# A change to a kernel

A Trainium2 kernel in raw Bass. Each change is traced through the code before it is run; then its result is given, and at the end why.

## The inputs

From the reference program:

~~~python
D_MODEL = 1024
BATCH = 1
SEQ = 512
DEPTH = 1
GLA_HEADS = 4
GLA_DK = 128
GLA_DV = 256
GLA_GATE_RANK = 16
GLA_TAU = 16.0
GLA_CHUNK = 64
NSA_HEADS = 8
NSA_GROUPS = 2
NSA_REP = NSA_HEADS // NSA_GROUPS
NSA_DH = 64
NSA_CMP_LEN = 32
NSA_CMP_STRIDE = 16
NSA_SLC_LEN = 64
NSA_N_SEL = 16
NSA_WINDOW = 512
NSA_Q_BLOCK = 128
D_FF = 2816
RMS_EPS = 1e-6
NEG = -1e30
GLA_QK_W = GLA_HEADS * GLA_DK
GLA_V_W = GLA_HEADS * GLA_DV
NSA_Q_W = NSA_HEADS * NSA_DH
NSA_KV_W = NSA_GROUPS * NSA_DH
NSA_GATE_W = NSA_HEADS * 3
IN_SPLITS = (GLA_QK_W, GLA_QK_W, GLA_V_W, GLA_V_W, GLA_GATE_RANK,
             NSA_Q_W, NSA_KV_W, NSA_KV_W, NSA_KV_W, NSA_KV_W, NSA_KV_W, NSA_KV_W,
             NSA_GATE_W, D_MODEL, D_MODEL)
IN_WIDTH = 4 * GLA_QK_W // 2 + 2 * GLA_V_W + GLA_GATE_RANK + NSA_Q_W + 6 * NSA_KV_W + NSA_GATE_W + 2 * D_MODEL
GRID_W = 64
D_MIX = D_MODEL
D_CONV = D_MIX // 2
D_ATTN = D_MIX - D_CONV
HEAD_DIM = 64
N_HEADS = D_ATTN // HEAD_DIM
CONV_WIDTH = 31
def setup_inputs(seed=0):
    out = dict(first_inputs(seed))
    for name, value in second_inputs(seed + 1).items():
        if name != "x":
            out[name + "_2"] = value
    return out
def setup_inputs(seed=0):
    import zlib
    import numpy as np
    out = dict(_drawn_inputs(seed))
    spreads = {}
    factors = {'nsa_cmp_pe_k': 8.0,
     'norm1_g_2': 8.0,
     'q_norm_g_2': 8.0,
     'k_norm_g_2': 8.0,
     'rpb_2': 8.0,
     'dw_bias_2': 20.001,
     'conv_ln_g_2': 29.197,
     'conv_ln_b_2': 31.276,
     'norm2_g_2': 5.865}
    for name, (base, spread) in spreads.items():
        noise = np.random.default_rng([zlib.crc32(name.encode()), seed]).standard_normal(out[name].shape)
        drawn = base * np.exp(spread * noise) if base else spread * noise
        out[name] = jnp.asarray(drawn.astype(out[name].dtype))
    for name, factor in factors.items():
        out[name] = (out[name] * factor).astype(out[name].dtype)
    return out
~~~

## The kernel

This version passes the check below. Parts that the changes do not touch are left out, as marked.

~~~python
import functools
from contextlib import ExitStack
import numpy as np
import concourse.bass as bass
from concourse import mybir
ALU = mybir.AluOpType
ACT = mybir.ActivationFunctionType
F32 = mybir.dt.float32
F32R = mybir.dt.float32r
I32 = mybir.dt.int32
AX = mybir.AxisListType
P = 128
S = 512
# ... lines 14 to 20 left out
GH, DK, DV, RANK, TAU, CH = 4, 128, 256, 16, 16.0, 64
# ... lines 22 to 28 left out
GW, GR, NAC = 64, 8, 16
# ... lines 30 to 46 left out
NBANK = 4
class Phase:
    def __init__(self, name, nt, k, c0, t0, b0):
        self.name, self.nt, self.k, self.c0, self.t0, self.b0 = name, nt, k, c0, t0, b0
# ... lines 51 to 70 left out
PH, NCHUNK, NTILE, NBLOCK = plan()
# ... lines 72 to 86 left out
PV_COLS = [("g_mix_pre", KD), ("g_mix_post", KD), ("g_ffn_pre", KD), ("g_ffn_post", KD),
           ("g_norm1", KD), ("g_norm2", KD), ("b_alpha", GH), ("gla_g", DV // P),
# ... lines 89 to 126 left out
def grid_bias(rpb):
    out = np.full((QC, GR, 3, NH, KC, GR), NEG, np.float32)
    for pat, i in enumerate((0, 1, 3)):
        for c in range(QC):
            col = QC * i + c
            first = min(max(col - NAC // 2, 0), GW - NAC)
            k0, b0 = first - KEY_BASE[i], first - col + NAC - 1
# ... lines 134 to 136 left out
def two_blocks_kernel(nc, A):
    with ExitStack() as ctx:
# ... lines 139 to 141 left out
        def sem(name):
            if name not in sems:
                sems[name] = ctx.enter_context(nc.semaphore(name))
            return sems[name]
# ... lines 146 to 185 left out
        with ExitStack() as gla:
            bT = sb("bT", [P, GH, S], F32, gla)
# ... lines 188 to 195 left out
        with ExitStack() as nsa:
            sb("bT_kept", [P, GH, S], F32, nsa)
# ... lines 198 to 304 left out
        def in1_bank(t):
            return {4: 6, 5: 7, 6: 5, 7: 4}.get(t, t % NBANK)
        def gu1_bank(t):
            return {4: 6, 5: 7, 6: 5, 7: 4}.get(t, (PH["gu1"].t0 + t) % NBANK)
        block = ctx.enter_context(nc.Block())
        @block.sync
        def _(sp):
# ... lines 312 to 319 left out
            for p in PH.values():
# ... lines 321 to 344 left out
                with sp.Fori(1 if p.c0 == 0 else 0, n4) as it:
# ... lines 346 to 350 left out
            for kt in range(KD):
                sp.wait_ge(sem("bank_free"), NBANK + PH["dn2"].t0 + kt + 1)
# ... lines 353 to 355 left out
        def _(pool):
# ... lines 357 to 360 left out
            def lows(c0, c1):
                with pool.Fori(0, (c1 - c0) // 2) as it:
# ... lines 363 to 382 left out
            def head_root(h):
                pool.wait_ge(sem("gla_rs"), GH + h + 1)
# ... lines 385 to 397 left out
            for h in range(GH):
                low((m + 2 * h) % 2, m + 2 * h + 1)
                head_gated(h)
                if h < GH - 1:
                    low((m + 2 * h + 1) % 2, m + 2 * h + 2)
                    head_root(h + 1)
            pool.wait_ge(sem("gla_fin"), 2 * GH)
            lows(m + 2 * GH - 1, PH["gu1"].c0 + 2)
# ... lines 406 to 421 left out
        def _(act):
# ... lines 423 to 427 left out
                    act.wait_ge(sem("chunk_done"), used)
# ... lines 429 to 431 left out
                    act.wait_ge(sem("chunk_done"), it * p.nc4 + (p.c0 + j + 1))
# ... lines 433 to 436 left out
                act.wait_ge(sem("chunk_done"), it * p.nc4 + (p.c0 + j + 1))
# ... lines 438 to 441 left out
                act.wait_ge(sem("chunk_done"), it * per + (p.c0 + j + 1))
                act.activation(wH[:, s, :], raw[:, s, :], ACT.Copy).then_inc(sem("w_hi"), 1)
            def gemm(p, evict=None, mid=None, sums=None):
                def body(it, tiles, base, last=False, mid=None):
                    q = 0
                    for t in range(tiles):
                        while q < p.last_chunk(t):
                            if sums is not None and q == p.last_chunk(t) - 1:
                                act.wait_ge(sem("chunk_done"), it * p.nc4 + (p.c0 + q + 1))
                                square(sums * KD + t, lambda: B[(p.t0 + t) % NBANK][:], it)
# ... lines 452 to 458 left out
                if mid is not None:
                    body(0, 4, 0, mid=mid)
                    with act.Fori(1, n4) as it:
                        body(it, 4, 0)
                elif p.name == PHASES[-1][0]:
                    with act.Fori(0, n4 - 1) as it:
                        body(it, 4, 0)
                    body(n4 - 1, 4, 0, True)
                else:
                    with act.Fori(0, n4) as it:
# ... lines 469 to 482 left out
            def high_of_x(use, gain, ready=None, norm=None, beside=False, kts=range(KD)):
                for kt in kts:
# ... lines 485 to 488 left out
                    if beside:
                        square(norm * KD + kt, lambda: xT[:, kt, :])
                for kt in range(KD if norm is not None and not beside else 0):
# ... lines 492 to 519 left out
            high_of_first(4)
            high_of_first(5)
            def group(p, base, tiles=4):
                for q in range(tiles * p.nc4 // 4):
                    ahead(p, base * p.nc4 // 4 + q)
            p = PH["in1"]
            ahead(p, 0)
            squares_of_x(2, 4)
            high_of_first(6)
            high_of_first(7)
            squares_of_x(4, KD)
            ahead(p, 1)
            rsqrt(1, B[4][:], D, (sem("sum_ready"), 1))
            ahead(p, 2)
            load_constants(0)
            ahead(p, 3)
            load_constants(1)
            for j in range(4):
                ahead(p, 4 + j)
                if j == 1:
                    load_constants(2)
                if j == 2:
                    act.dma_start(w1k[:], A["w1k"].rearrange("p (l o) -> p l o", o=DH)).then_inc(sem("small_landed"), 16)
                if j == 3:
                    act.dma_start(w1v[:], A["w1v"].rearrange("p (l o) -> p l o", o=DH)).then_inc(sem("small_landed"), 16)
                    load_compression()
            with act.Fori(2, 3) as it:
                for j in range(4):
                    ahead(p, j, it)
            act.wait_ge(sem("gate_T"), 1)
            act.activation(gates[:], B[6][:].rearrange("p (t c) -> p t c", t=TT)[:, :, GATE_ROW:GATE_ROW + 3 * NH],
                           ACT.Sigmoid).then_inc(sem("gates_ready"), 1)
            group(p, 12)
            act.wait_ge(sem("cmp_hid"), 1)
            for i in range(2):
                act.activation(hid[:, i, :], B[7][:, i * 64:i * 64 + NCMP], ACT.Silu).then_inc(sem("hid_ready"), 1)
            act.preload_act_table_set("natural_log_exp_and_others")
            def high_of_keys(br):
                for g, rows in enumerate(group_rows):
                    for half in (rows, group_rows[1 - g]):
                        act.activation(KX[br, g, 0][half], KSRC[br][rows], ACT.Copy).then_inc(sem("keys_hi"), 1)
            def log_gate(h):
                act.wait_ge(sem("alpha_z"), h + 1)
                if h >= 2:
                    act.wait_ge(sem("b_ready"), h - 1)
                lnb = tmp[:, h % 2, :]
                act.activation(lnb, B[ALPHA_BANK[h]][:], ACT.Abs, bias=vec("b_alpha", h)).then_inc(sem("la_act"), 1)
                act.wait_ge(sem("la_act"), 3 * h + 1)
                act.activation(lnb, lnb, ACT.Exp, scale=-1.0).then_inc(sem("la_act"), 1)
                act.wait_ge(sem("la_act"), 3 * h + 2)
                act.activation(lnb, lnb, ACT.Ln, bias=1.0).then_inc(sem("la_act"), 1)
            log_gate(0)
            log_gate(1)
            group(p, 16, 2)
            act.wait_ge(sem("kin_ready"), 4)
            act.wait_ge(sem("v_S"), 2)
            high_of_keys(0)
            high_of_keys(1)
            group(p, 18, 2)
# ... lines 579 to 588 stand in the diff
                act.activation(ke[:], bh, ACT.Exp, scale=-1 / TAU).then_inc(sem("gla_exp"), 1)
                act.activation(dec[:], bT[:, bass.ds(h, 1), CH - 1::CH], ACT.Exp, scale=1 / TAU)\
                    .then_inc(sem("gla_exp"), 1)
# ... lines 592 to 597 stand in the diff
                ahead_beside(PH["r"], 0, h, 2)
                for e in range(2):
                    act.wait_ge(sem("gla_o"), h * 2 + (e + 1))
                    act.activation(sq[:, e, :], B[e][:], ACT.Square).then_inc(sem("gla_sq"), 1)
            def queries(r):
# ... lines 603 to 611 stand in the diff
            def root_of_heads():
                act.wait_ge(sem("gla_head"), GH + 1)
                for h in range(GH):
                    act.activation(rs4[h], bT[:, h, :], ACT.Ln).then_inc(sem("gla_rs"), 1)
                for h in range(GH):
                    act.wait_ge(sem("gla_rs"), h + 1)
                    act.activation(rs4[h], rs4[h], ACT.Exp, scale=-0.5).then_inc(sem("gla_rs"), 1)
                act.preload_act_table_set("exp_and_others")
            def tanh_of_r(n):
                act.wait_ge(sem("bank_free"), NBANK + PH["mgn"].t0)
                if n >= 2:
                    act.wait_ge(sem("r_silu"), n - 1)
                act.activation(tmp[:, n % 2, :], pj[:, GRR + n, :], ACT.Tanh, scale=0.5).then_inc(sem("r_tanh"), 1)
            def probabilities(r, j):
                k = r * (PER_R - 1) + j - 1
                done = maxima_before(r, j)
                for g in range(NG):
                    for u, (_, _, cols) in enumerate(windows(j)):
                        done += 1
                        act.wait_ge(sem("nsa_max"), done)
                        p = pS[:, k % 2, g, cols]
                        act.activation(p, p, ACT.Exp, scale=-1.0, bias=nmx[:, k % 2, u, g:g + 1],
                                       accum_out=rsum[:, k % 2, u, g:g + 1]).then_inc(sem("nsa_exp"), 1)
            def over_sums(r, j):
                k = r * (PER_R - 1) + j - 1
                act.wait_ge(sem("nsa_gsc"), k + 1)
                for g in range(NG):
                    for u, (_, _, cols) in enumerate(windows(j)):
                        p = pS[:, k % 2, g, cols]
                        act.activation(p, p, ACT.Copy, scale=gsc[:, k % 2, u, g:g + 1]).then_inc(sem("nsa_p"), 1)
            def heads_out(r):
                act.wait_ge(sem("nsa_pv"), (r + 1) * PER_R)
                act.activation(pj[:, NQ + r, :], B[OBANK[r % 2]][:], ACT.Copy).then_inc(sem("nsa_out"), 1)
            for s, (r, j) in enumerate(NSTEPS):
                if j == 0:
                    act.wait_ge(sem("cmp_sub"), r + 1)
                    act.activation(scS[:], scS[:], ACT.Exp, scale=2.0 ** -r).then_inc(sem("cmp_exp"), 1)
                else:
                    if j - 1 in M_DONE:
                        ahead_beside(PH["mgn"], M_DONE.index(j - 1), r, 4)
                    probabilities(r, j)
                if j == 0 and r:
                    ahead_beside(PH["mgn"], 3, r - 1, 4)
                if j:
                    over_sums(r, j)
                if (r, j) == (0, 0):
                    root_of_heads()
                for n in TANH_AT.get(s, ()):
                    tanh_of_r(n)
                if j == 2 and r:
                    heads_out(r - 1)
                if j == 3 and r < NR - 1:
                    queries(r + 1)
            act.wait_ge(sem("gla_fin"), 2 * GH)
            act.wait_ge(sem("og_room"), 1)
            for kt in range(KD):
                if kt == OG_ROOM:
                    act.wait_ge(sem("chunk_done"), PH["mgn"].c0 + 2 * KD)
                act.activation(aH[:, kt, :], pj[:, GRR + kt, :], ACT.Copy).then_inc(sem("og_hi"), 1)
            ahead_beside(PH["mgn"], 3, NR - 1, 4)
            heads_out(NR - 1)
            def gate(dst, tiles):
                act.wait_ge(sem("bank_free"), NBANK + PH["mgn"].t0 + tiles)
# ... lines 675 to 681 left out
            def high_mix(it, t):
                act.wait_ge(sem("pn_mix"), it * 4 + (t + 1))
                act.activation(aH[:, bass.ds(it * 4 + t, 1), :], B[(PH["pn"].t0 + t) % NBANK][:].unsqueeze(1), ACT.Copy)\
# ... lines 685 to 698 left out
            def swiglu(p, before, norm, by_k=False):
# ... lines 700 to 732 left out
                with act.Fori(2 if by_k else 1, p.nt // 4) as it:
# ... lines 734 to 745 left out
            def evicted(t):
                act.wait_ge(sem("bank_free"), NBANK + p.t0 + t + 1)
# ... lines 748 to 882 left out
            def square_and_high(t):
                square(n5 + 4 + t, lambda: xT[:, t, :], wait=(sem("bank_free"), NBANK + q.t0 + t + 1))
# ... lines 885 to 901 left out
        def _(pe):
            def tile_products(p, it, base, tiles, H, L, first=None, mid=None, turn=0, after=None, order=None, alone=None, idle=False):
                for t in range(tiles):
# ... lines 905 to 907 left out
                        pe.wait_ge(sem("bank_free"), it * 4 + (p.t0 + base + t + 1))
                    bank = B[(p.t0 + base + t) % NBANK] if alone is None else alone
                    for k in range(p.k):
# ... lines 911 to 915 left out
                        if first is not None and t == 0:
                            name, base_ = first if isinstance(first, tuple) else (first, 0)
# ... lines 918 to 925 left out
                            mm.then_inc(sem("chunk_done"), 1)
                        if after is not None and t == 0:
                            after(k)
            def gemm(p, H=aH, L=aL, first=None, mid=None, turn=0):
                n4 = p.nt // 4
                if first is not None:
                    tile_products(p, 0, 0, 4, H, L, first, mid, turn)
                with pe.Fori(0 if first is None else 1, n4) as it:
# ... lines 934 to 936 left out
            def beside(p, it, per, banks, units, ago):
                for u in units:
                    t, k = u // KD, u % KD
                    bank = B[banks[t % len(banks)]]
                    s = (p.c0 + t) % 2
                    if k == 0:
                        pe.wait_ge(sem("bank_free"), it * per + (NBANK + p.t0 + t - ago))
                        pe.wait_ge(sem("w_lo"), it * per + (p.c0 + t + 1))
                    hi, lo = wH[:, s, k * P:(k + 1) * P], wL[:, s, k * P:(k + 1) * P]
                    pe.matmul(bank[:], hi, aH[:, k, :], start=(k == 0), stop=False)
                    pe.matmul(bank[:], hi, aL[:, k, :], start=False, stop=False)
                    mm = pe.matmul(bank[:], lo, aH[:, k, :], start=False, stop=(k == KD - 1))
                    if k == KD - 1:
                        mm.then_inc(sem("chunk_done"), 1)
                return mm
# ... lines 952 to 977 left out
            def group(g, tiles=4, **kw):
                tile_products(p, 0, 4 * g, tiles, aH, aL, **kw)
            pe.wait_ge(sem("bank_free"), NBANK)
# ... lines 981 to 1000 left out
                    mm.then_inc(sem("chunk_done"), 1)
                if k == 5:
                    pe.wait_ge(sem("ones_landed"), 16)
                    total(KD, B[4])
            for t in range(4, 8):
                if t == 7:
                    pe.wait_ge(sem("bank_free"), NBANK + 1)
                tile_products(p, 0, t, 1, aH, aL, alone=B[in1_bank(t)], idle=True)
            group(2)
            pe.wait_ge(sem("ct_landed"), 48)
            pe.wait_ge(sem("bank_free"), NBANK + p.t0 + 8)
            for tile, bank, name in ((VST, B[4], "v_T"), (VWT, B[5], "v_T"), (MISC, B[6], "gate_T")):
                for t in range(TT):
                    mm = pe.transpose(bank[:, t * P:(t + 1) * P], pj[:, tile, t * P:(t + 1) * P], ident)
                mm.then_inc(sem(name), 1)
            for t in range(TT):
                mm = pe.transpose(B[7][:, t * P:(t + 1) * P], nr[:, t * P:(t + 1) * P], ident)
            mm.then_inc(sem("nr_T"), 1)
            def values_by_token(g):
                for k in range(KD):
                    q = p.c0 + 4 * g + k // 2
                    s, cols = q % 2, slice(k % 2 * S, (k % 2 + 1) * S)
                    if k % 2 == 0:
                        pe.wait_ge(sem("w_lo"), q + 1)
                    for t in range(TT):
                        if k == 0:
                            pe.wait_ge(sem("bank_free"), p.t0 + 4 * g + t + 1)
                        bank, tokens = B[(p.t0 + 4 * g + t) % NBANK], slice(t * P, (t + 1) * P)
                        pe.matmul(bank[:], aH[:, k, tokens], wH[:, s, cols], start=(k == 0), stop=False)
                        pe.matmul(bank[:], aL[:, k, tokens], wH[:, s, cols], start=False, stop=False)
                        mm = pe.matmul(bank[:], aH[:, k, tokens], wL[:, s, cols], start=False, stop=(k == KD - 1))
                    if k % 2:
                        mm.then_inc(sem("chunk_done"), 1)
            values_by_token(3)
            pe.wait_ge(sem("small_landed"), 16 * 5)
            pe.wait_ge(sem("kin_ready"), 4)
            pe.wait_ge(sem("v_root"), 1)
            for i, w1 in enumerate((w1k, w1v)):
                for l in range(CL):
                    for g in range(NG):
                        r = slice(g * DH, (g + 1) * DH)
                        mm = pe.matmul(B[7][r, i * 64:i * 64 + NCMP], w1[r, l, :], kin[i][r, l, :],
                                       start=(l == 0), stop=(l == CL - 1))
            mm.then_inc(sem("cmp_hid"), 1)
            def log_gate(h):
                pe.matmul(B[ALPHA_BANK[h]][:], wa2[:, h * DK:(h + 1) * DK], pj[0:RANK, MISC, :], start=True, stop=True)\
                    .then_inc(sem("alpha_z"), 1)
            pe.wait_ge(sem("v_S"), 2)
            log_gate(0)
            log_gate(1)
            values_by_token(4)
            pe.wait_ge(sem("hid_ready"), 2)
            pe.wait_ge(sem("gates_ready"), 1)
            pe.wait_ge(sem("b_ready"), 2)
            for g in range(NG):
                r = slice(g * DH, (g + 1) * DH)
                pe.matmul(B[6][r, 0:NCMP], w2k[r, :], hid[r, 0, :], start=True, stop=True)
                mm = pe.matmul(B[(7, 5)[g]][0:NCMP, 0:DH], hid[r, 1, :], w2v[r, :], start=True, stop=True)
            mm.then_inc(sem("cmp_kv"), 1)
            group(5)
            log_gate(2)
# ... lines 1062 to 1076 stand in the diff
                pe.wait_ge(sem("gla_qk"), h * 3 + 3)
                for t in range(TT):
                    mm = pe.transpose(B[4][:, t * P:(t + 1) * P], kd[:, t * P:(t + 1) * P], ident)
                mm.then_inc(sem("gla_kdT"), 1)
                for t in range(TT):
                    c = slice(t * P, (t + 1) * P)
                    mm = pe.matmul(B[5][:, c], ke[:, c], qe[:, c], start=True, stop=True)
                mm.then_inc(sem("gla_s"), 1)
# ... lines 1085 to 1090 stand in the diff
                              start=True, stop=True).then_inc(sem("gla_upd"), 1)
                gate_products()
                pe.wait_ge(sem("gla_att"), h + 1)
                pe.wait_ge(sem("gla_st"), h * (NCH - 1) + (NCH - 1))
                for e in range(2):
                    ec = slice(e * P, (e + 1) * P)
                    for t in range(TT):
                        pe.matmul(B[e][:, t * P:(t + 1) * P], vS[:, t, ec], attnT[:, t, :], start=True, stop=(t == 0),
                                  skip_group_check=True)
                        for c in (2 * t, 2 * t + 1):
                            if c:
                                cc = slice(c * CH, (c + 1) * CH)
                                mm = pe.matmul(B[e][:, cc], st[:, c - 1, ec], qe[:, cc], start=False, stop=True,
                                               skip_group_check=True)
                    mm.then_inc(sem("gla_o"), 1)
                gate_products()
# ... lines 1107 to 1112 stand in the diff
            def gate_products(n):
                for u in range(done[0], done[0] + n):
                    mm = beside(PH["mgn"], u // (4 * KD), 4, MBANK, (u % (4 * KD),), 1)
                    if u == 4 * KD * NR - sum(M_DRAIN) - 1:
                        mm.then_inc(sem("og_room"), 1)
                done[0] += n
            def scores(s, r, j):
                if j == 0:
                    pe.wait_ge(sem("nsa_qlo"), (r + 1) * NG)
                if s == 0:
                    pe.wait_ge(sem("keys_c"), 8)
                    pe.wait_ge(sem("keys_lo"), 8)
                if r + j:
                    pe.wait_ge(sem("nsa_max"), maxima_before(r, j))
                if j == 0:
                    for g in range(NG):
                        for i in range(TT):
                            mm = pe.matmul(B[SBANK[g]][:, i * 2 * NCP:(i + 1) * 2 * NCP], qst[:, r % 2, g, i * P:(i + 1) * P],
                                           kcx[:, g, :], start=True, stop=True)
                        mm.then_inc(sem("nsa_s"), 1)
                    return
                for g in range(NG):
                    for br, i, cols in windows(j):
                        for part in range(2):
                            mm = pe.matmul(B[SBANK[g]][:, cols], qst[:, r % 2, g, i * P:(i + 1) * P],
                                           KX[br, g, part][:, 0:(i + 1) * P], start=(part == 0), stop=(part == 1))
                    mm.then_inc(sem("nsa_s"), 1)
            def turned(r, j):
                if j == 0:
                    if r:
                        pe.wait_ge(sem("nsa_pTS"), r * T_OF_R)
                    pe.wait_ge(sem("cmp_p"), r + 1)
                    for i in range(TT):
                        mm = pe.transpose(B[TBANK[0]][0:NG * NCP, i * P:(i + 1) * P],
                                          scS[:, i, :, :].rearrange("p g n -> p (g n)"), ident)
                    mm.then_inc(sem("nsa_pT"), 1)
                    return
                k = r * (PER_R - 1) + j - 1
                pe.wait_ge(sem("nsa_pTS"), r * T_OF_R + 1 + (j - 1) * NG)
                for g in range(NG):
                    pe.wait_ge(sem("nsa_p"), heads_before(r, j) + (g + 1) * len(WINDOWS[j]))
                    for n in range(TT):
                        mm = pe.transpose(B[TBANK[g]][:, n * P:(n + 1) * P], pS[:, k % 2, g, n * P:(n + 1) * P], ident)
                    mm.then_inc(sem("nsa_pT"), 1)
            def values(r, j):
                out = B[OBANK[r % 2]]
                pe.wait_ge(sem("nsa_pTS"), r * T_OF_R + 1 + j * NG)
                if j == 0:
                    if r >= 2:
                        pe.wait_ge(sem("nsa_out"), r - 1)
                    pe.matmul(out[:], vcS[:], pT[0:NG * NCP, 0, :], start=True, stop=False,
                              skip_group_check=True).then_inc(sem("nsa_pv"), 1)
                    return
                for n, (br, i, kt) in enumerate(key_blocks(j)):
                    for g in range(NG):
                        mm = pe.matmul(out[rows[g], i * P:(i + 1) * P], vv[br][:, kt, rows[g]], pT[:, g, n * P:(n + 1) * P],
                                       start=False, stop=(br == 1 and kt == i), skip_group_check=True)
                mm.then_inc(sem("nsa_pv"), 1)
            pe.wait_ge(sem("bank_free"), NBANK + PH["mgn"].t0)
            for s in range(len(NSTEPS) + 2):
                if s == 0:
                    pe.wait_ge(sem("gla_raw"), GH)
# ... lines 1175 to 1177 left out
                elif s < len(NSTEPS):
                    scores(s, *NSTEPS[s])
                    if s == 1:
                        pe.wait_ge(sem("gla_head"), GH + 1)
# ... lines 1182 to 1190 left out
            gemm(PH["pg"], first="og_lo")
            pe.wait_ge(sem("on_lo"), KD // 2)
            gemm(PH["pn"], onH, onL)
            gemm(PH["out1"], first=("bank_free", NBANK + PH["pn"].t0))
# ... lines 1195 to 1207 left out
                        pe.wait_ge(sem("bank_free"), p.t0 + t + 1)
# ... lines 1209 to 1214 left out
                    mm.then_inc(sem("chunk_done"), 1)
            for t in range(4, 8):
                if t == 6:
                    pe.wait_ge(sem("bank_free"), NBANK + p.t0 + 1)
                tile_products(p, 0, t, 1, aH, aL, alone=B[gu1_bank(t)], idle=True,
                              after=(lambda k: total(3 * KD, B[5]) if k == 6 else None) if t == 4 else None)
            with pe.Fori(2, p.nt // 4) as it:
                tile_products(p, it, 0, 4, aH, aL)
            gemm(PH["dn1"], fH, fL, first=("ff_fL", 2))
# ... lines 1224 to 1259 left out
            def value_turns(pp, half):
                bank = B[6 if pp < 3 else 4]
                if half == 0:
                    pe.wait_ge(sem("bank_free"), NBANK + PH["in2"].t0 + IN2.index(("v", pp)) + 1)
# ... lines 1264 to 1312 left out
            bank0, bank1 = (B[(p.t0 + t) % NBANK] for t in range(2))
            s0, s1 = (p.c0 % 2, (p.c0 + 1) % 2)
            pe.wait_ge(sem("w_lo"), p.c0 + 1)
            pe.wait_ge(sem("bank_free"), p.t0 + 1)
# ... lines 1317 to 1332 left out
            pe.wait_ge(sem("bank_free"), p.t0 + 2)
# ... lines 1334 to 1336 left out
            low_products(range(KD - 3, KD)).then_inc(sem("chunk_done"), 1)
# ... lines 1338 to 1341 left out
            mm.then_inc(sem("chunk_done"), 1)
            for t in range(2, NT2):
                if t >= 4:
                    pe.wait_ge(sem("bank_free"), NBANK + p.t0 + max(t - 1, 1))
                pe.wait_ge(sem("w_lo"), p.c0 + t + 1)
                for k in range(KD):
# ... lines 1348 to 1368 left out
                    mm = block_product(B[(p.t0 + t) % NBANK if t < 4 else t % 2], (p.c0 + t) % 2, k, aH[:, k, :], aL[:, k, :], k == 0, k == KD - 1)
                mm.then_inc(sem("chunk_done"), 1)
            p = PH["out2"]
            seen = set()
            for n, (t, k) in enumerate(OUT2):
# ... lines 1374 to 1393 left out
                if t not in seen:
                    if t == 0:
                        pe.wait_ge(sem("bank_free"), NBANK + p.t0 - 1)
# ... lines 1397 to 1401 left out
                    if t == 3:
                        pe.wait_ge(sem("bank_free"), NBANK + p.t0)
# ... lines 1404 to 1427 left out
                    mm.then_inc(sem("chunk_done"), 1)
# ... lines 1429 to 1432 left out
            gemm(PH["gu2"], first="h4_lo", mid=lambda: total(5 * KD + 4 + KD, B[4]), turn=4)
            gemm(PH["dn2"], fH, fL, first=("ff_fL", KF + 2))
        @block.vector
        def _(dve):
# ... lines 1437 to 1442 left out
            dve.memset(nr[:, 0:1], 0.0).then_inc(sem("bank_free"), NBANK)
# ... lines 1444 to 1479 left out
            def evict(p, write, first=0, last=None):
                with dve.Fori(first, p.nt // 4 if last is None else last) as it:
                    for t in range(4):
                        dve.wait_ge(sem("chunk_done"), it * p.nc4 + (p.c0 + p.last_chunk(t)))
                        write(it, t, B[(p.t0 + t) % NBANK])
# ... lines 1485 to 1487 left out
                        .then_inc(sem("bank_free"), 1)
                return write
            def copy_and_square(p, dst, u):
# ... lines 1491 to 1493 left out
                        .then_inc(sem("bank_free"), 1)
                    add_square(u * KD + t, it)
                evict(p, write, 0, 1)
                for t in range(4, KD):
                    dve.wait_ge(sem("sq_ready"), u * KD + t + 1)
                    dve.tensor_copy(dst[:, t, :], B[(p.t0 + t) % NBANK][:]).then_inc(sem("bank_free"), 1)
# ... lines 1500 to 1525 left out
            def group(g, tiles=4, first=0):
                for t in range(4 * g + first, 4 * g + first + tiles):
                    dve.wait_ge(sem("chunk_done"), p.c0 + t + 1)
                    slot = t + IN1_FIRST if t < IN1_EARLY else t - IN1_EARLY
                    dve.tensor_tensor(pj[:, slot, :], B[(p.t0 + t) % NBANK][:], nr[:], ALU.mult)\
                        .then_inc(sem("bank_free"), 1)
            for t in range(8):
                dve.wait_ge(sem("chunk_done"), max(t + 1, 4))
                dve.tensor_tensor(pj[:, IN1_FIRST + t, :], B[in1_bank(t)][:], nr[:], ALU.mult).then_inc(sem("bank_free"), 1)
            dve.wait_ge(sem("bank_free"), NBANK + p.t0 + 8)
            for i, (tile, pe_name) in enumerate(((KCT, "pe_k"), (VCT, "pe_v"))):
                for a in range(CL // CST):
                    src = pj[:, tile, a * CST:a * CST + NCMP * CST].rearrange("p (n b) -> p b n", b=CST)
                    pos = pv[:, PV_AT[pe_name] + a * CST:PV_AT[pe_name] + (a + 1) * CST].unsqueeze(2)\
                        .to_broadcast([P, CST, NCMP])
                    dve.tensor_tensor(kin[i][:, a * CST:(a + 1) * CST, :], src, pos, ALU.add).then_inc(sem("kin_ready"), 1)
            group(2)
            dve.wait_ge(sem("v_T"), 2)
            dve.tensor_copy(vsS[:], B[4][:].rearrange("p (t c) -> p t c", t=TT)).then_inc(sem("v_S"), 1)
            dve.tensor_copy(vwS[:], B[5][:].rearrange("p (t c) -> p t c", t=TT)).then_inc(sem("v_S"), 1)
            dve.wait_ge(sem("nr_T"), 1)
            dve.tensor_copy(root, B[7][:].rearrange("p (t c) -> p t c", t=TT)[:, :, 0]).then_inc(sem("v_root"), 1)
            dve.wait_ge(sem("v_root"), 1)
            def values_by_token(g):
                dve.wait_ge(sem("chunk_done"), p.c0 + 4 * g + 4)
                for t in range(TT):
                    dve.tensor_scalar(v_by_token[:, t, (g - 3) * S:(g - 2) * S], B[(p.t0 + 4 * g + t) % NBANK][:], root[:, t:t + 1],
                                      None, ALU.mult).then_inc(sem("bank_free"), 1)
            values_by_token(3)
            dve.wait_ge(sem("ct_landed"), 48)
            def log_gate(h):
                dve.wait_ge(sem("la_act"), 3 * h + 3)
                link(dve.tensor_scalar(bT[:, h, :], B[ALPHA_BANK[h]][:], vec("b_alpha", h), 0.0, ALU.add, ALU.min))
                link(dve.tensor_tensor(bT[:, h, :], bT[:, h, :], tmp[:, h % 2, :], ALU.subtract))
                dve.tensor_tensor_scan(bT[:, h, :], cst("reset"), bT[:, h, :], 0.0, ALU.mult, ALU.add)\
                    .then_inc(sem("b_ready"), 1)
            log_gate(0)
            log_gate(1)
            dve.memset(attnT[:], 0.0).then_inc(sem("attn_zero"), 1)
            values_by_token(4)
            def low_of_keys(br):
                for g in (1, 0):
                    rows, other = group_rows[g], group_rows[1 - g]
                    dve.wait_ge(sem("keys_hi"), 4 * br + 4)
                    if g == 0:
                        dve.wait_ge(sem("keys_lo"), 4 * br + 2)
                    for half in (other, rows):
                        dve.tensor_tensor(KX[br, g, 1][half], KSRC[br][rows], KX[br, g, 0][rows].bitcast(F32), ALU.subtract)\
                            .then_inc(sem("keys_lo"), 1)
                        if g == 0 and half is other:
                            dve.wait_ge(sem("keys_lo"), 4 * br + 3)
            low_of_keys(0)
            link(dve.memset(kcT[:], 0.0))
            link(dve.memset(vcS[:], 0.0))
            dve.wait_ge(sem("cmp_kv"), 1)
            dve.tensor_copy(kcT[:, 0:NCMP], B[6][:, 0:NCMP]).then_inc(sem("cmp_out"), 1)
            for g in range(NG):
                dve.tensor_copy(vcS[g * NCP:g * NCP + NCMP, g * DH:(g + 1) * DH], B[(7, 5)[g]][0:NCMP, 0:DH])\
                    .then_inc(sem("cmp_out"), 1)
            dve.wait_ge(sem("cmp_out"), 1)
            for g, rows in enumerate(group_rows):
                for half in (rows, group_rows[1 - g]):
                    dve.tensor_copy(kcx[half, g, 0:NCP], kcT[rows, :]).then_inc(sem("keys_c"), 1)
                dve.wait_ge(sem("keys_c"), 4 * g + 2)
                for half in (rows, group_rows[1 - g]):
                    dve.tensor_tensor(kcx[half, g, NCP:], kcT[rows, :], kcx[rows, g, 0:NCP].bitcast(F32), ALU.subtract)\
                        .then_inc(sem("keys_c"), 1)
            group(5)
            log_gate(2)
# ... lines 1595 to 1611 stand in the diff
                    .then_inc(sem("gla_dif"), 1)
                dve.wait_ge(sem("gla_exp"), h * 4 + 3)
                dve.scalar_tensor_tensor(qe[:], pj[:, bass.ds(h + GQ, 1), :], DK ** -0.5, qe[:], ALU.mult, ALU.mult)\
                    .then_inc(sem("gla_qk"), 1)
# ... lines 1616 to 1621 stand in the diff
                                    B[5][:].rearrange("p (t c) -> p t c", t=TT)).then_inc(sem("gla_att"), 1)
                gate_tile(h, 0)
                for c in range(NCH - 1):
                    u = upd_bank(c)
                    dve.wait_ge(sem("gla_upd"), h * (NCH - 1) + min(NCH - 1, 4 * (c // 4) + 3 + c % 2))
                    if c == 0:
                        dve.tensor_copy(st[:, 0, :], u).then_inc(sem("gla_st"), 1)
                    else:
                        dve.wait_ge(sem("gla_st"), h * (NCH - 1) + c)
                        dve.scalar_tensor_tensor(st[:, c, :], st[:, c - 1, :], dec[:, c:c + 1], u, ALU.mult, ALU.add)\
                            .then_inc(sem("gla_st"), 1)
                dve.wait_ge(sem("gla_sq"), h * 2 + 2)
                dve.wait_ge(sem("gla_qk"), h * 3 + 3)
                dve.tensor_scalar(pj[:, bass.ds(h + GQ, 1), :], B[0][:].unsqueeze(1), vec("gla_g", 0), None, ALU.mult)
                dve.tensor_scalar(pj[:, bass.ds(h + GK, 1), :], B[1][:].unsqueeze(1), vec("gla_g", 1), None, ALU.mult).then_inc(sem("gla_raw"), 1)
                gate_tile(h, 1)
# ... lines 1638 to 1643 stand in the diff
                    dve.wait_ge(sem("nsa_qhi"), r * NG + g + 1)
                    dve.scalar_tensor_tensor(qst[group_rows[1 - g], r % 2, g, :], pj[rows, NQ + r, :], DH ** -0.5 * 2.0 ** r,
                                             qst[rows, r % 2, g, :].bitcast(F32), ALU.mult, ALU.subtract).then_inc(sem("nsa_qlo"), 1)
            low_of_queries(0)
            dve.wait_ge(sem("gates_ready"), 1)
            gview = gates[:].rearrange("p i (g r b) -> p r b i g", g=NG, r=NR)
            gcmp = gates[:].rearrange("p i (g r b) -> p b i g r", g=NG, r=NR)[:, 0]
            dve.tensor_tensor(gcmp, gcmp, maskc[:, :, :, 0:1].to_broadcast([P, TT, NG, NR]), ALU.mult).then_inc(sem("gates_valid"), 1)
            def compressed(r):
                for g in range(NG):
                    dve.wait_ge(sem("nsa_s"), r * PER_R * NG + g + 1)
                    if r:
                        dve.wait_ge(sem("nsa_pT"), (r - 1) * T_OF_R + 1)
                    parts = B[SBANK[g]][:, 0:TT * 2 * NCP].rearrange("p (i a n) -> p a i n", a=2, n=NCP)
                    dve.tensor_tensor(scS[:, :, g, :], parts[:, 0], biasc[:, :, g, :], ALU.add).then_inc(sem("cmp_half"), 1)
                    dve.wait_ge(sem("cmp_half"), r * NG + g + 1)
                    dve.tensor_tensor(scS[:, :, g, :], parts[:, 1], scS[:, :, g, :], ALU.add).then_inc(sem("nsa_max"), 1)
                dve.wait_ge(sem("nsa_max"), maxima_before(r, 1))
                dve.tensor_reduce(cmx[:], scS[:], AX.X, ALU.max).then_inc(sem("cmp_dve"), 1)
                dve.wait_ge(sem("cmp_dve"), r * 4 + 1)
                dve.tensor_tensor(scS[:], scS[:], cmx[:].unsqueeze(3).to_broadcast([P, TT, NG, NCP]), ALU.subtract)\
                    .then_inc(sem("cmp_sub"), 1)
            def compressed_over_sums(r):
                dve.wait_ge(sem("cmp_exp"), r + 1)
                dve.tensor_reduce(csum[:], scS[:], AX.X, ALU.add).then_inc(sem("cmp_dve"), 1)
                dve.wait_ge(sem("cmp_dve"), r * 4 + 2)
                dve.reciprocal(csum[:], csum[:]).then_inc(sem("cmp_dve"), 1)
                dve.wait_ge(sem("cmp_dve"), r * 4 + 3)
                dve.wait_ge(sem("gates_valid"), 1)
                dve.tensor_tensor(cgsc[:], csum[:], gview[:, r, 0], ALU.mult).then_inc(sem("cmp_dve"), 1)
                dve.wait_ge(sem("cmp_dve"), r * 4 + 4)
                dve.tensor_tensor(scS[:], scS[:], cgsc[:].unsqueeze(3).to_broadcast([P, TT, NG, NCP]), ALU.mult)\
                    .then_inc(sem("cmp_p"), 1)
            def masked_max(r, j):
                k = r * (PER_R - 1) + j - 1
                if k >= 2:
                    dve.wait_ge(sem("nsa_pT"), (k - 2) // (PER_R - 1) * T_OF_R + 1 + ((k - 2) % (PER_R - 1) + 1) * NG)
                for g in range(NG):
                    dve.wait_ge(sem("nsa_s"), (r * PER_R + j) * NG + g + 1)
                    for u, (_, i, cols) in enumerate(windows(j)):
                        dve.tensor_tensor_reduce(out=pS[:, k % 2, g, cols], in0=B[SBANK[g]][:, cols], in1=biasg[g][:, S - (i + 1) * P:S],
                                                 scale=-2.0 ** -r, scalar=3e38, op0=ALU.add, op1=ALU.min,
                                                 accum_out=nmx[:, k % 2, u, g:g + 1]).then_inc(sem("nsa_max"), 1)
            def gate_over_sum(r, j):
                k = r * (PER_R - 1) + j - 1
                nw = len(WINDOWS[j])
                dve.wait_ge(sem("nsa_exp"), heads_before(r, j) + NG * nw)
                dve.reciprocal(gsc[:, k % 2, 0:nw], rsum[:, k % 2, 0:nw]).then_inc(sem("nsa_rec"), 1)
                dve.wait_ge(sem("nsa_rec"), k + 1)
                dve.tensor_tensor(gsc[:, k % 2, 0:nw], gsc[:, k % 2, 0:nw], gates_of(r, j), ALU.mult).then_inc(sem("nsa_gsc"), 1)
            def copied(r, j):
                if r + j:
                    dve.wait_ge(sem("nsa_pv"), r * PER_R + j)
                if j == 0:
                    dve.wait_ge(sem("nsa_pT"), r * T_OF_R + 1)
                    dve.tensor_copy(pT[0:NG * NCP, 0, :], B[TBANK[0]][0:NG * NCP, :]).then_inc(sem("nsa_pTS"), 1)
                    return
                for g in range(NG):
                    dve.wait_ge(sem("nsa_pT"), r * T_OF_R + 1 + (j - 1) * NG + g + 1)
                    dve.tensor_copy(pT[:, g, :], B[TBANK[g]][:]).then_inc(sem("nsa_pTS"), 1)
            def gate_out(r, t):
                if r * 4 + t == KD:
                    dve.wait_ge(sem("gla_fin"), 2 * GH)
                beside(PH["mgn"], r, 4, t, B[MBANK[t % 2]], 0)
# ... lines 1708 to 1729 left out
            dve.wait_ge(sem("gla_fin"), 2 * GH)
# ... lines 1731 to 1735 left out
                dve.tensor_tensor(s_, bank[:], s_, ALU.mult).then_inc(sem("bank_free"), 1)
# ... lines 1737 to 1743 left out
            def mix_bank(t):
                return B[(PH["pn"].t0 + t) % NBANK][:]
            def add_gated(t):
                p = PH["pn"]
                dve.wait_ge(sem("chunk_done"), p.c0 + t // 4 * p.nc4 + p.last_chunk(t % 4))
# ... lines 1749 to 1753 left out
                dve.tensor_tensor(aL[:, t, :], mix_bank(t), aH[:, t, :].bitcast(F32), ALU.subtract).then_inc(sem("bank_free"), 1)
# ... lines 1755 to 1778 left out
            def swiglu_pair(p, before, it, j, gate_bank, up_bank, gate_done, up_done):
                dve.wait_ge(sem("chunk_done"), it * 4 + (p.c0 + gate_done))
                dve.wait_ge(sem("ff_fL"), it * 2 + (before + j + 1))
                dve.tensor_tensor(sq[:, j, :], gate_bank[:], nr[:], ALU.mult).then_inc(sem("bank_free"), 1)
                dve.wait_ge(sem("bank_free"), it * 4 + (NBANK + p.t0 + 2 * j + 1))
                dve.sem_inc(sem("ff_gate"), 1)
                dve.wait_ge(sem("chunk_done"), it * 4 + (p.c0 + up_done))
                dve.tensor_tensor(tmp[:, j, :], up_bank[:], nr[:], ALU.mult).then_inc(sem("bank_free"), 1)
                dve.wait_ge(sem("bank_free"), it * 4 + (NBANK + p.t0 + 2 * j + 2))
# ... lines 1788 to 1793 left out
            def swiglu(p, before, first=0):
                with dve.Fori(first, p.nt // 4) as it:
                    for j in range(2):
                        swiglu_pair(p, before, it, j, B[(p.t0 + 2 * j) % NBANK], B[(p.t0 + 2 * j + 1) % NBANK], 2 * j + 1, 2 * j + 2)
# ... lines 1798 to 1813 left out
            def out_of_psum(t):
                dve.wait_ge(sem("chunk_done"), p.c0 + t + 1)
                bank = B[(p.t0 + t) % NBANK if t < 4 else t % 2][:]
# ... lines 1817 to 1819 left out
                    dve.tensor_tensor(dst, bank, nr[:], ALU.mult).then_inc(sem("bank_free"), 1)
# ... lines 1821 to 1827 left out
                                  nrc[:].rearrange("p (c r) -> p c r", r=GR), ALU.mult).then_inc(sem("bank_free"), 1)
# ... lines 1829 to 1996 left out
                    dve.wait_ge(sem("chunk_done"), p.c0 + {3: 5, 5: 6, 6: 7, 7: 8}[t])
                dve.tensor_tensor(xT[:, t, :], B[OUT2_BANK[t]][:], xT[:, t, :], ALU.add).then_inc(sem("bank_free"), 1)
# ... lines 1999 to 2019 left out
            for t in range(KD):
                dve.wait_ge(sem("chunk_done"), p.c0 + (t // 4) * p.nc4 + p.last_chunk(t % 4))
                dve.tensor_tensor(xT[:, t, :], B[(p.t0 + t) % NBANK][:], xT[:, t, :], ALU.add).then_inc(sem("bank_free"), 1)
def lay_out(inputs):
# ... lines 2024 to 2031 left out
    at = np.cumsum([0, GH * DK, GH * DK, GH * DV, GH * DV, RANK, NH * DH] + 6 * [NG * DH] + [gw, D, D])
# ... lines 2033 to 2087 left out
~~~

## The check

Each version is built for the chip and then run in the instruction-level simulator with its race detector on. The run must end, and the outputs must be finite and agree with the reference within bounds. A version can fail by a data race, a semaphore race, a deadlock, NaN or inf, wrong values, a read of memory that it has not written, or a refusal by the build. The simulator fills memory that was never written with NaN and refuses most reads of bytes that still belong to an earlier tile.

## Change 1, to the kernel above

~~~diff
--- before.py
+++ after.py
@@ -579,10 +579,10 @@
             group(p, 20)
             log_gate(2)
             log_gate(3)
-            group(p, 24, 3)
-            act.wait_ge(sem("bank_free"), NBANK + PH["r"].t0)
+            group(p, 24, 2)
+            act.wait_ge(sem("bank_free"), NBANK + p.t0 + 24)
             act.wait_ge(sem("b_ready"), GH)
-            def head_of_gla(h):
+            def factors_of_gla(h):
                 bh = bT[:, bass.ds(h, 1), :]
                 act.wait_ge(sem("gla_head"), h + 1)
                 act.activation(qe[:], bh, ACT.Exp, scale=1 / TAU).then_inc(sem("gla_exp"), 1)
@@ -592,6 +592,7 @@
                 act.wait_ge(sem("gla_dif"), h + 1)
                 act.activation(kd[:], kd[:], ACT.Exp, scale=1 / TAU).then_inc(sem("gla_exp"), 1)
                 act.activation(vS[:], v_by_token[:, :, bass.ds(h * DV, DV)], ACT.Copy).then_inc(sem("gla_vS"), 1)
+            def head_of_gla(h):
                 act.wait_ge(sem("gla_kdT"), h + 1)
                 act.activation(kdS[:], B[4][:].rearrange("p (t e) -> p t e", t=TT), ACT.Copy)\
                     .then_inc(sem("gla_kdS"), 1)
@@ -603,9 +604,12 @@
                 for g, rows in enumerate(group_rows):
                     act.activation(qst[rows, r % 2, g, :], pj[rows, NQ + r, :], ACT.Copy, scale=DH ** -0.5 * 2.0 ** r)\
                         .then_inc(sem("nsa_qhi"), 1)
+            factors_of_gla(0)
+            group(p, 26, 1)
             with act.Fori(0, GH - 1) as h:
                 head_of_gla(h)
                 ahead_beside(PH["r"], 1, h, 2)
+                factors_of_gla(h + 1)
             head_of_gla(GH - 1)
             queries(0)
             ahead_beside(PH["r"], 1, GH - 1, 2)
@@ -1062,15 +1066,12 @@
             pe.wait_ge(sem("cmp_out"), 1 + NG)
             log_gate(3)
             group(6, 3)
-            pe.wait_ge(sem("bank_free"), NBANK + PH["r"].t0)
-            pe.wait_ge(sem("b_ready"), GH)
-            pe.wait_ge(sem("attn_zero"), 1)
-            with pe.Fori(0, GH) as h:
+            def head_of_gla(h, ago):
                 at = [0]
                 def gate_products():
                     n = R_UNITS[at[0]]
                     first = sum(R_UNITS[:at[0]])
-                    beside(PH["r"], h, 2, (3,), range(first, first + n), 0)
+                    beside(PH["r"], h, 2, (3,), range(first, first + n), ago if first == 0 else 0)
                     at[0] += 1
                 gate_products()
                 pe.wait_ge(sem("gla_head"), h + 1)
@@ -1085,6 +1086,8 @@
                 gate_products()
                 pe.wait_ge(sem("gla_vS"), h + 1)
                 pe.wait_ge(sem("gla_kdS"), h + 1)
+                if ago:
+                    pe.wait_ge(sem("bank_free"), NBANK + PH["r"].t0)
                 for c in range(NCH - 1):
                     r = slice((c % 2) * CH, (c % 2) * CH + CH)
                     pe.matmul(upd_bank(c), kdS[r, c // 2, :], vS[r, c // 2, :],
@@ -1107,6 +1110,9 @@
                 pe.wait_ge(sem("gla_sq"), h * 2 + 2)
                 pe.matmul(B[4][:], ones, sq[:, 0, :], start=True, stop=False)
                 pe.matmul(B[4][:], ones, sq[:, 1, :], start=False, stop=True).then_inc(sem("gla_ms"), 1)
+            head_of_gla(0, 3)
+            with pe.Fori(1, GH) as h:
+                head_of_gla(h, 0)
             vv = (vsS, vwS)
             rows = [slice(g * DH, (g + 1) * DH) for g in range(NG)]
             done = [0]
@@ -1595,17 +1601,16 @@
             log_gate(3)
             group(6, 1)
             low_of_keys(1)
-            group(6, 2, 1)
-            dve.wait_ge(sem("bank_free"), NBANK + PH["r"].t0)
+            group(6, 1, 1)
+            dve.wait_ge(sem("bank_free"), NBANK + p.t0 + 24)
             dve.wait_ge(sem("b_ready"), GH)
-            dve.wait_ge(sem("attn_zero"), 1)
             def beside(p, it, per, t, bank, first):
                 dve.wait_ge(sem("chunk_done"), it * per + (p.c0 + t + 1))
                 dve.tensor_tensor(pj[:, bass.ds(it * per + (first + t), 1), :], bank[:].unsqueeze(1), nr[:].unsqueeze(1), ALU.mult)\
                     .then_inc(sem("bank_free"), 1)
             def gate_tile(h, t):
                 beside(PH["r"], h, 2, t, B[3], GRR)
-            with dve.Fori(0, GH) as h:
+            def factors_of_gla(h):
                 bh = bT[:, bass.ds(h, 1), :].rearrange("p o (n c) -> p (o n) c", c=CH)
                 dve.tensor_tensor(kd[:].rearrange("p (n c) -> p n c", c=CH),
                                   bh[:, :, CH - 1:CH].to_broadcast([P, NCH, CH]), bh, ALU.subtract)\
@@ -1616,6 +1621,11 @@
                 dve.tensor_tensor(ke[:], pj[:, bass.ds(h + GK, 1), :], ke[:], ALU.mult).then_inc(sem("gla_qk"), 1)
                 dve.wait_ge(sem("gla_exp"), h * 4 + 4)
                 dve.tensor_tensor(kd[:], pj[:, bass.ds(h + GK, 1), :], kd[:], ALU.mult).then_inc(sem("gla_qk"), 1)
+            factors_of_gla(0)
+            group(6, 1, 2)
+            dve.wait_ge(sem("bank_free"), NBANK + PH["r"].t0)
+            dve.wait_ge(sem("attn_zero"), 1)
+            def head_of_gla(h):
                 dve.wait_ge(sem("gla_s"), h + 1)
                 dve.sem_inc(sem("dve_held"), 1)
                 dve.copy_predicated(attnT[:], cst("causal64").bitcast(I32).unsqueeze(1).to_broadcast([P, TT, P]),
@@ -1638,6 +1648,10 @@
                 dve.wait_ge(sem("gla_ms"), h + 1)
                 dve.tensor_scalar(bT[:, bass.ds(h, 1), :], B[4][:], 1.0 / DV, EPS, ALU.mult, ALU.add)\
                     .then_inc(sem("gla_head"), 1)
+            with dve.Fori(0, GH - 1) as h:
+                head_of_gla(h)
+                factors_of_gla(h + 1)
+            head_of_gla(GH - 1)
             dve.wait_ge(sem("gla_head"), GH + 1)
             def low_of_queries(r):
                 for g, rows in enumerate(group_rows):
~~~

### Trace

1. Hunks in order.
 - ACT: `group(p, 24, 3)` becomes `group(p, 24, 2)`. The gate drops from `NBANK + PH["r"].t0` to `NBANK + p.t0 + 24`, and the head splits into `factors_of_gla` (qe, ke, dec, kd, vS) and `head_of_gla`.
 - ACT: `factors_of_gla(0)`, then `group(p, 26, 1)`. The loop runs head h, `ahead_beside`, factors h+1.
 - PE: waits on `bank_free`, `b_ready` and `attn_zero` go. Head 0 is peeled with `ago=3`, and the `bank_free` wait returns before the `upd_bank` matmuls.
 - DVE: tile 26's eviction moves behind `factors_of_gla(0)`, the `attn_zero` wait moves below it, and the loop is rotated.

2. Numbers. `group(6, 3)` on PE makes in1 tiles 24, 25, 26, and r starts next. The DVE groups, the first eight tiles and the two `values_by_token` calls release each tile once. With `p.t0` = 0 (first phase; `plan()` is left out), `NBANK + p.t0 + 24` = 28 means tiles 0 to 23 are evicted. `NBANK + PH["r"].t0` = 31 means tile 26 is too. Banks: tile 23 in 3, tile 24 in 0, 25 in 1, 26 in 2. All printed increments of `bank_free` in this stretch come from DVE.

3. Does PE write bank 3 too early? In `beside` for h=0, t=0, k=0 the wait is `NBANK + p.t0 + t - ago` = 4+27+0-3 = 28. Bank 3 last held tile 23, whose eviction brings the count to 28. The bank is free exactly then, while DVE may still be reading banks 0 to 2, which are different banks.

4. Could the weaker wait also apply to r tile 1 of head 0? `ago` is passed for the whole first call. If `R_UNITS[0]` exceeded KD = 8, unit 8 would wait 29 and overwrite an unevicted bank 3. In the old code such a call would have waited for r tile 0's eviction, which DVE does in `gate_tile(h, 0)` after `gla_s`, which PE signals after that call. That would have hung the passing kernel, so the first call has at most 8 units. Later calls have `first != 0` and use 0.

5. The waits removed from PE. Transposes into B[4] and products into B[5] follow `gla_qk` ≥ 3. DVE sends those after its own `b_ready` ≥ GH, so all log gates have read their alpha banks, and ACT's reads there precede through `la_act`. The `cmp_out` reads of banks 5 to 7 are earlier on DVE, and PE waited for `1 + NG` itself. `attn_zero` protects attnT: PE reads it only after `gla_att`, whose producer DVE has passed the moved `attn_zero` wait before `copy_predicated`. The removed waits are covered.

6. `upd_bank(c)` is not printed. It may be any of banks 0 to 2 or beyond. The line `if ago: pe.wait_ge(sem("bank_free"), NBANK + PH["r"].t0)` stands before the first such matmul and demands 31, tile 26 evicted. B[0] and B[1] outputs come later still. Closed for every possible choice.

7. Does DVE read pj before it is written? `factors_of_gla(0)` reads slots GQ+0 and GK+0. The slot constants are left out. Evicted before it are tiles up to 25; only tile 26 is late. Tiles 20 to 26 land in seven adjacent slots, and four-tile blocks beginning there would start at tile 20 or 24 if the blocks are aligned to the printed groups. Tile 24 would also be complete, since DVE then waits in `low_of_keys(1)` for `keys_lo` of a later DVE instruction on a strict FIFO queue. Tile 25's completion is not waited for before `ke` is formed, but nothing printed puts head 0 there. Exact slots remain unseen.

8. Does ACT overwrite something early? At 28 with `b_ready` = 4, DVE may still be doing tile 24 and `low_of_keys(1)`, which touch pj, KSRC and KX. ACT writes qe, ke, dec and vS, then kd after `gla_dif`. v_by_token was written by tiles 12 to 19, so vS reads finished data. Compression weights and hid were consumed before `cmp_out`, and tmp before `b_ready`. No printed line aliases the new writes with KX or pj; the allocation lines are left out.

9. Cycle test at the start. ACT `ahead` waits for chunk j done and refills a two-slot buffer, so 24 yields chunk 26 and 25 yields chunk 27, r's first. ACT then does factors 0: it needs `gla_dif` 1, which DVE gives after tile 25. PE needs chunk 26 for tile 26, already supplied, then r units from chunk 27. DVE needs `gla_exp` 3 and 4 from ACT, both before `group(p, 26, 1)`. DVE then evicts tile 26, already produced by PE before the head. PE's wait for 31 is met. No arrow returns; r's second chunk comes from ahead 26, needed only by unit 8.

10. Rotated loops. Trip h=0: DVE head 0 ends with `gla_head` to 2 (the initial increment implied by `GH + 1`), then factors 1 emits `gla_dif` 2 and waits `gla_exp` 7 and 8. ACT factors 1 waits `gla_head` 2 and supplies increments 5 to 8. Trip h=1 gives 9 to 12. Last trip h=2 gives factors 3, ending at 16, and head 3 follows. ACT's order per head equals the old one: `ahead_beside(PH["r"], 1, h, 2)` precedes factors h+1.

11. Overwrite by factors h+1. qe, ke, vS and dec are rewritten after `gla_head` h+2, which follows `gla_ms` h+1, issued by PE after all matmuls of head h, which the Trainium skill says complete in program order. DVE's `dec` reads precede that increment. kd is rewritten by DVE behind the same `gla_ms` wait. Closed.

12. PE loop `Fori(1, GH)` with `ago` 0: for h=1, t=0 the wait is 4+27+2, both r tiles of head 0 evicted. Counts agree. Python integers for h in the peeled calls fit `bass.ds` and the waits; no operand changes engine or memory.

13. Forecast: no printed fault emerges. The riskiest new access is the bank 3 matmul under `ago=3`, closed by the wait for 28 together with step 4. The unseen slot map and allocations leave a small risk of a race.

Verdict before the run: it passes the check (chance of passing: 87 in 100).

### Result

The version passed the check. It also gave the right result on a Trainium2 chip.

## Why change 1 passed

A near version failed with a data race:

~~~text
PsumBankConflict: PSUM bank conflict (core 0): PE WRITE(bank2) and the earlier DVE READ(bank2) both use PSUM bank 2, partitions 0-31, and nothing orders them: the earlier instruction is DVE instruction #94 and engine PE is only synchronized with DVE instructions through #93.
Prior Instruction I-8691 : DVE TensorTensor wait:S[chunk_done]>=27 out=[dt.float32@pj_set+7168:[[17920, 128], [1, 512]]] in=[dt.float32@bank2_set:[[512, 128], [1, 512]], dt.float32@nr_set:[[512, 128], [1, 512]]] op=AluOpType.mult  update:S[bank_free]++1
[cut]
~~~

From that version to this one:

~~~diff
--- before.py
+++ after.py
@@ -1087,4 +1087,6 @@
                 pe.wait_ge(sem("gla_vS"), h + 1)
                 pe.wait_ge(sem("gla_kdS"), h + 1)
+                if ago:
+                    pe.wait_ge(sem("bank_free"), NBANK + PH["r"].t0)
                 for c in range(NCH - 1):
                     r = slice((c % 2) * CH, (c % 2) * CH + CH)
~~~

The easiest place to break is among PE's `upd_bank(c)` matmuls of head 0. Change 1 evicts in1 tile 26 only after `factors_of_gla(0)`, and it removes PE's wait before the head loop. The `gla_qk` increments, and the ACT signals PE waits on, can all arrive while DVE still has to read bank 2 (26 % 4).

The added `if ago:` wait for `NBANK + PH["r"].t0` closes this. It is 4 + 27 = 31, which DVE reaches only when tile 26 is evicted. Before the change, the same wait stood ahead of the loop.

The near version lacks only these two lines. Its message names I-8691, the DVE read of bank 2 behind `chunk_done>=27`, which is tile 26. PE was synchronized only through DVE #93, and the read is #94, just behind the last `gla_qk` multiply. The PE instruction is cut; it is likely an `upd_bank` matmul.

The earlier bank 3 write is safe: `ago=3` gives 4 + 27 - 3 = 28, exactly the eviction of tile 23.

The deciding rule, from the message and the PSUM page, is that two engines on one bank and quadrant must be ordered. The counts come from the code. The version also gave the right result on the chip.

The trace in hindsight. The forecast was right. Step 6 decided it: without `upd_bank` printed, it showed that waiting for 31 covers any choice among banks 0 to 2, and the near version's conflict on bank 2 bears that out. Steps 3 and 4 rightly closed the bank 3 write at 28, including the test that unit 8 would wait for only 29.

One detail of step 8 is false: it puts the write of vS before that of kd. In `factors_of_gla` ACT waits for `gla_dif`, writes kd, and only then writes vS. The conclusion stands, since vS still reads only finished tiles.

Step 7 rested on a guess about `GK` and the slot map. The message puts tile 26 at 7168 / 512 = slot 14, so tiles 20 to 26 take slots 8 to 14; `GQ` and `GK` stay unprinted, and the pass settles that doubt for the simulator. Steps 8 and 9 leaned on the left-out allocations and `ahead`; the pass shows no race or deadlock there.

To carry over. When a bank's eviction is moved later on one engine and a blanket wait before a loop is removed on another, find the first write to each affected bank and check that the count awaited there includes that eviction.
